# A change to a kernel

A Trainium2 kernel in raw Bass. Each change is traced through the code before it is run; then its result is given, and at the end why.

## The inputs

From the reference program:

~~~python
D_MODEL = 2048
BATCH = 1
SEQ = 512
DEPTH = 1
CHUNK = 64
D_RWKV = D_MODEL // 2
D_HGRN = D_MODEL - D_RWKV
RWKV_HEAD = 64
RWKV_HEADS = D_RWKV // RWKV_HEAD
DECAY_RANK = max(32, int(round(1.8 * D_RWKV ** 0.5 / 32)) * 32)
A_RANK = max(32, int(round(1.8 * D_RWKV ** 0.5 / 32)) * 32)
VRES_RANK = max(32, int(round(1.3 * D_RWKV ** 0.5 / 32)) * 32)
HGRN_EXPAND = 128
HGRN_HEADS = D_HGRN // HGRN_EXPAND
HGRN_HEAD_V = D_HGRN // HGRN_HEADS
RWKV_COLS = 4 * D_RWKV + DECAY_RANK + A_RANK
HGRN_COLS = 4 * D_HGRN
IN_COLS = RWKV_COLS + HGRN_COLS
ALPHA = (2 * DEPTH) ** 0.25
BETA = (8 * DEPTH) ** -0.25
LN_EPS = 1e-5
GN_EPS = 64e-5
RMS_EPS = 1e-5
LB_FLOOR = 1e-30
DEPTH_2 = 2
Q_BLOCK = 128
N_MIXERS = 2
EPS = 1e-6
A_HEADS = 16
A_NOPE = 128
A_ROPE = 64
A_QK = A_NOPE + A_ROPE
A_V = 128
A_Q_LORA = 512
A_KV_LORA = 512
A_WIDTH = A_HEADS * A_V
A_IN = A_Q_LORA + A_KV_LORA + A_ROPE + A_WIDTH
ROPE_THETA = 10000.0
B_HEADS = 8
B_HD = 128
B_V = 2 * B_HD
def setup_inputs(seed=0):
    out = dict(first_inputs(seed))
    for name, value in second_inputs(seed + 1).items():
        if name != "x":
            out[name + "_2"] = value
    return out
def setup_inputs(seed=0):
    import zlib
    import numpy as np
    out = dict(_drawn_inputs(seed))
    spreads = {}
    factors = {'w_decay_up': 8.0,
     'a0': 5.928,
     'k_k': 8.0,
     'k_a': 5.586,
     'ln_x_w': 5.898,
     'ln_x_b': 8.0,
     'g_norm_w': 4.612,
     'a_norm_2': 8.0,
     'a_q_norm_2': 8.0,
     'a_kv_norm_2': 8.0,
     'a_q_gain_2': 8.0,
     'a_k_gain_2': 8.0,
     'b_norm_2': 3.537,
     'b_q_gain_2': 6.818,
     'b_k_gain_2': 6.805,
     'b_lambda_q2_2': 11.087,
     'b_subln_2': 62.168,
     'b_lambda_k1_2': 4.473}
    for name, (base, spread) in spreads.items():
        noise = np.random.default_rng([zlib.crc32(name.encode()), seed]).standard_normal(out[name].shape)
        drawn = base * np.exp(spread * noise) if base else spread * noise
        out[name] = __import__('jax').numpy.asarray(drawn.astype(out[name].dtype))
    for name, factor in factors.items():
        out[name] = (out[name] * factor).astype(out[name].dtype)
    return out
~~~

## The kernel

This version passes the check below. Parts that the changes do not touch are left out, as marked.

~~~python
from contextlib import ExitStack
import numpy as np
import concourse.bass as bass
from concourse import mybir
ACT = mybir.ActivationFunctionType
ALU = mybir.AluOpType
AX = mybir.AxisListType
F32 = mybir.dt.float32
F32R = mybir.dt.float32r
I32 = mybir.dt.int32
P = 128
SEQ = 512
# ... lines 13 to 16 left out
CHUNK = 64
NC_R = SEQ // CHUNK
# ... lines 19 to 64 left out
LEVELS = (2, 4, 8, 16, 32)
# ... lines 66 to 111 left out
    def done(self, name, turn=0):
        return turn * self.n + (self.order.index(name) + 2)
    def mark(self, name):
        assert self.order[self.at % self.n] == name, (self.order[self.at % self.n], name)
        self.at += 1
        return self.sem
    def so_far(self, turn=0):
        return turn * self.n + (self.at % self.n + 1)
    def after(self, turns=1):
# ... lines 121 to 151 left out
def build(nc, io):
    stack = ExitStack()
    with stack:
# ... lines 155 to 163 left out
        work = [stack.enter_context(nc.psum_tensor(f"work{b}", [P, 512], F32)) for b in range(4)]
# ... lines 165 to 249 left out
        def project(pe, unit, tile, bank, parity=0):
# ... lines 251 to 414 left out
        ch = lambda text, n=NC_R: " ".join(text.format(c) for c in range(n))
# ... lines 416 to 418 left out
        RW_PE = steps("rw_pe", "AB0 AB1 AK0 AK1 Vs Ks Bs T0 " + lv("Y{0} G{0} X{0}").replace(f" G{LEVELS[-1]}", "") + " " +
                      ch("AS{0} U{0} S{0} O{0}", NC_R - 1) + " AS7 U7 O7 back")
        RW_ACT = steps("rw_act", "tz Vs Ks Bs T0 " + " ".join(f"Sd{c}" for c in range(1, NC_R - 1)) + " gsq")
        RW_DVE = steps("rw_dve", "d_v s_v bv mB0 mB1 mK0 mK1 tt1 tt2 d_z s_z zz " + lv("Y{0} T{0} X{0}").replace(f" T{LEVELS[-1]}", "") + " " +
                       ch("AS{0} U{0} S{0}", NC_R - 1) + " AS7 U7 gmean gcen gvar gvar2 " + tagged("g_") +
                       " on o1 o2 out")
        LORA_DVE = steps("lora_dve", "zero_y d s")
        lora_tanh = sem("lora_tanh")
        a2 = Arena(nc, stage2_start, nc.sbuf_usable_end)
        Y0 = 516
        y = a2.take("y", 4 * Y0)
        sh = tokens(a2.take("shifted", 4 * SEQ)[:, :], SEQ)
        ar = a2.take("ar", 2 * SEQ)[:, :].rearrange("p (c x t) -> p c x t", c=NC_R, x=2)
        b_s = a2.take("b_scaled", SEQ)
        k_s = a2.take("k_scaled", SEQ)
        nb = a2.take("tri_b", 2 * SEQ)[:, :].rearrange("p (c x t) -> p c x t", c=NC_R, x=2)
        nk = a2.take("tri_k", 2 * SEQ)[:, :].rearrange("p (c x t) -> p c x t", c=NC_R, x=2)
        v_t = a2.take("v_tok", SEQ)
        k_t = a2.take("k_tok", SEQ)
        b_t = a2.take("b_tok", SEQ)
        a_gate, log_w, k_mod, bonus, log_l, e_exc, e_inc, e_neg, kk, gate, diff, sq_k = (
            a2.take(f"rw_{n}", SEQ)[:, :] for n in ("a_gate", "log_w", "k_mod", "bonus", "log_l", "e_exc", "e_inc",
                                                    "e_neg", "kk", "gate", "diff", "sq_k"))
        wa = a2.take("wa", SEQ)
        lora_s = a2.take("lora_s", P)
        st = a2.take("state", 2 * 64)
        st_d = a2.take("state_decayed", 64)
        as_s = a2.take("as_s", 64)
        u_s = a2.take("u_s", 64)
        small = a2.take("rw_small", 7 * 8)
        ends = small[:, 48:56]
        a2b = Arena(nc, o_start + 4 * PAIRS * SEQ, stage_start)
        tri, tri_t, y_m, g_cen, g_out, g_sq, rk = (a2b.take(f"rw_{n}", SEQ)[:, :] for n in
                                                   ("tri", "tri_t", "y_m", "g_cen", "g_out", "g_sq", "rk"))
        HEADS = (slice(0, 64), slice(64, 128))
        yt = lambda j: y[:, j * Y0 + 1:j * Y0 + 1 + SEQ]
        y_prev = lambda j: y[:, j * Y0:j * Y0 + SEQ]
        R_, K_, V_, Z_ = range(4)
        mask_ar = c_rwkv[:, CR_AR:CR_AR + P].rearrange("p (x t) -> p x t", x=2)
        c32 = lambda c: slice(c * 32, (c + 1) * 32)
        c64 = lambda c: slice(c * 64, (c + 1) * 64)
        def rwkv_project(pe, p, tiles):
            for j in tiles:
                yield from project(pe, U_RWKV + 8 * p + 2 * j, T_RWKV + 4 * p + j, j)
        def rwkv_pe(pe):
            run(rwkv_project(pe, 0, (R_, K_)))
            pe.wait_ge(lora_tanh, 1)
            part = rwkv_project(pe, 0, (V_, Z_))
            for _ in rwkv_prep_pe(pe, 0):
                run(part, 8)
            run(part)
            for i in range(PAIRS - 1):
                part = rwkv_project(pe, i + 1, (R_, K_))
                for parts in rwkv_within_pe(pe, i):
                    run(part, parts)
                run(part)
                part = rwkv_project(pe, i + 1, (V_, Z_))
                for parts in rwkv_chunks_pe(pe, i, rwkv_prep_pe(pe, i + 1)):
                    run(part, parts)
                run(part)
            part = hgrn_project(pe, 0)
            for parts in rwkv_within_pe(pe, PAIRS - 1):
                run(part, parts)
            for parts in rwkv_chunks_pe(pe, PAIRS - 1, iter(())):
                run(part, parts)
            run(part)
            stage_end(pe, 2, [(RW_PE.sem, RW_PE.after(PAIRS))])
        def rwkv_prep_pe(pe, p):
            need = lambda steps, name: pe.wait_ge(steps.sem, steps.done(name, p))
            need(PR_ACT, "lora")
            pe.matmul(work[1][:, :], lora_s[RANK:P, :], wa[RANK:P, :], start=True, stop=True)
            pe.matmul(work[2][:, :], lora_s[0:RANK, :], wa[0:RANK, :], start=True, stop=True)\
              .then_inc(PR_PE.mark("lin"), 1)
            yield
            need(PR_ACT, "sq")
            for b in range(TB):
                mm = pe.matmul(work[1][:, 2 * b:2 * b + 2], sq_k[:, b * P:(b + 1) * P], head_ones[:, 0:P:64],
                               start=True, stop=True)
            mm.then_inc(PR_PE.mark("ss"), 1)
            yield
            need(PR_DVE, "rk")
            pe.matmul(work[2][:, :], head_ones, rk, start=True, stop=True).then_inc(PR_PE.mark("bonus"), 1)
            yield
            need(PR_DVE, "rsx")
            for b in range(TB):
                mm = pe.transpose(work[1][:, b * P:(b + 1) * P], sq_k[:, b * P:(b + 1) * P], ident)
            mm.then_inc(PR_PE.mark("inv"), 1)
# ... lines 506 to 512 stand in the diff
                        need(PR_DVE, "R")
                    elif half == 0:
                        need(RW_DVE, "bv")
                    hold()
                    for c in range(4 * half, 4 * half + 4):
                        for hs in HEADS:
# ... lines 519 to 526 stand in the diff
                for c in range(NC_R):
# ... lines 528 to 534 stand in the diff
                for hs in HEADS:
                    mm = pe.matmul(work[2][hs, c64(c)], tri_t[hs, c64(c)], ident[hs, hs], start=True, stop=True)
            mm.then_inc(RW_PE.mark("T0"), 1)
            yield 1
            need(RW_ACT, "T0")
            for m in LEVELS:
                if m > 2:
                    need(RW_DVE, f"T{m // 2}")
                hold()
                for c in range(NC_R):
                    for hs in HEADS:
                        mm = pe.matmul(work[0][hs, c64(c)], nb[hs, c, 0], tri[hs, c64(c)], start=True, stop=True)
                mm.then_inc(RW_PE.mark(f"Y{m}"), 1)
                yield 2
                need(RW_DVE, f"Y{m}")
                hold()
                for c in range(NC_R if m < LEVELS[-1] else 0):
                    for hs in HEADS:
                        even, _ = halves(y_m[hs, c64(c)], m)
                        mm = pe.matmul(work[1][hs, c32(c)], tri_t[hs, c64(c)], even, start=True, stop=True)
                if m < LEVELS[-1]:
                    mm.then_inc(RW_PE.mark(f"G{m}"), 1)
                for c in range(NC_R):
                    for hs in HEADS:
                        _, odd = halves(tri_t[hs, c64(c)], m)
                        mm = pe.matmul(work[2][hs, c32(c)], y_m[hs, c64(c)], odd, start=True, stop=True)
                mm.then_inc(RW_PE.mark(f"X{m}"), 1)
                yield 2
        def rwkv_chunks_pe(pe, p, prep):
            need = lambda steps, name: pe.wait_ge(steps.sem, steps.done(name, p))
# ... lines 565 to 588 stand in the diff
                    for hs in HEADS:
                        pe.matmul(work[0][hs, 128:192], b_t[hs, c64(c)], u_s[hs, :], start=True, stop=False)
                        mm = pe.matmul(work[0][hs, 128:192], k_t[hs, c64(c)], v_t[hs, c64(c)], start=False, stop=True)
                    mm.then_inc(RW_PE.mark(f"S{c}"), 1)
                for hs in HEADS:
                    if c:
                        pe.matmul(work[3][hs, c64(c)], ar[hs, c, 1], st[hs, old], start=True, stop=False)
# ... lines 596 to 602 stand in the diff
            for c in range(NC_R):
                for hs in HEADS:
                    mm = pe.matmul(work[0][hs, c64(c)], g_cen[hs, c64(c)], ident[hs, hs], start=True, stop=True)
            mm.then_inc(RW_PE.mark("back"), 1)
        def rwkv_act(act):
            act.wait_ge(LORA_DVE.sem, LORA_DVE.done("zero_y"))
            tile_done(act, U_LORA + 1)
            act.activation(yt(0), proj[3][:, :], ACT.Copy).then_inc(tile_free, 1)
            act.wait_ge(LORA_DVE.sem, LORA_DVE.done("s"))
            act.activation(wa[0:RANK, :], wa[0:RANK, :], ACT.Tanh).then_inc(lora_tanh, 1)
            def take_tiles(p, tiles):
                for j in tiles:
                    tile_done(act, U_RWKV + 8 * p + 2 * j + 1)
                    act.activation(yt(j), proj[j][:, :], ACT.Copy).then_inc(tile_free, 1)
            take_tiles(0, (R_, K_))
            act.wait_ge(lora_tanh, 1)
            run(rwkv_prep_act(act, 0))
            take_tiles(0, (V_, Z_))
            with act.Fori(0, PAIRS - 1) as i:
                rwkv_within_act(act, i)
                take_tiles(i + 1, (R_, K_))
                rwkv_chunks_act(act, i, rwkv_prep_act(act, i + 1))
                take_tiles(i + 1, (V_, Z_))
            rwkv_within_act(act, PAIRS - 1)
            rwkv_chunks_act(act, PAIRS - 1, iter(()))
            stage_end(act, 2, [(RW_ACT.sem, RW_ACT.after(PAIRS))])
        def rwkv_prep_act(act, p):
            need = lambda steps, name: act.wait_ge(steps.sem, steps.done(name, p))
            act.activation(lora_s[:, :], lora[:, bass.ds(p * P, P)], ACT.Copy).then_inc(PR_ACT.mark("lora"), 1)
            need(PR_PE, "lin")
            act.activation(a_gate, work[1][:, :], ACT.Tanh, bias=h1("a0", p), scale=0.5).then_inc(PR_ACT.mark("ta"), 1)
            act.activation(log_w, work[2][:, :], ACT.Tanh, bias=h1("w0", p), scale=0.5).then_inc(PR_ACT.mark("tw"), 1)
            yield
            need(PR_DVE, "kx")
            act.activation(sq_k, kk, ACT.Square).then_inc(PR_ACT.mark("sq"), 1)
            yield
            need(PR_DVE, "L")
            act.activation(e_inc, log_l, ACT.Exp).then_inc(PR_ACT.mark("einc"), 1)
            act.activation(e_neg, log_l, ACT.Exp, scale=-1.0).then_inc(PR_ACT.mark("eneg"), 1)
            yield
            need(PR_DVE, "Lx")
            act.activation(e_exc, e_exc, ACT.Exp).then_inc(PR_ACT.mark("eexc"), 1)
        def rwkv_within_act(act, p):
            need = lambda steps, name: act.wait_ge(steps.sem, steps.done(name, p))
            for name, dst, bank in (("Vs", v_t[:, :], 3), ("Ks", k_t[:, :], 1), ("Bs", b_t[:, :], 0), ("T0", tri, 2)):
                if name == "Vs":
                    need(RW_DVE, "s_z")
                    act.activation(gate, sh[:, Z_], ACT.Tanh, scale=0.5).then_inc(RW_ACT.mark("tz"), 1)
                need(RW_PE, name)
                act.activation(dst, work[bank][:, :], ACT.Copy).then_inc(RW_ACT.mark(name), 1)
        def rwkv_chunks_act(act, p, prep):
            need = lambda steps, name: act.wait_ge(steps.sem, steps.done(name, p))
            need(RW_DVE, f"X{LEVELS[-1]}")
            for c in range(1, NC_R - 1):
                if c in PREP_ACT_BEFORE:
                    next(prep, None)
                need(RW_DVE, f"S{c - 1}")
                old = slice((c % 2) * 64, (c % 2) * 64 + 64)
                act.activation(st_d[:, :], st[:, old], ACT.Copy, scale=ends[:, c:c + 1])\
                   .then_inc(RW_ACT.mark(f"Sd{c}"), 1)
            run(prep)
            need(RW_DVE, "gcen")
            act.activation(g_sq, g_cen, ACT.Square).then_inc(RW_ACT.mark("gsq"), 1)
        PREP_PE_AT = (1, 3, 5, 6)
        PREP_ACT_BEFORE = (1, 2, 4, 5)
        PREP_DVE_OPS = ((1, 1, 1), (1, 1, 1), (1, 1, 1), (1, 1, 1), (4, 4, 3), (1, 1, 0), (1, 1, 0), (0, 0, 0))
        def rwkv_dve(dve):
            for j in range(4):
                ins = dve.memset(y[:, j * Y0:j * Y0 + 1], 0.0)
            ins.then_inc(LORA_DVE.mark("zero_y"), 1)
            dve.wait_ge(tile_free, T_LORA + 1)
            dve.wait_ge(LORA_DVE.sem, LORA_DVE.done("zero_y"))
            dve.tensor_tensor(diff, y_prev(0), yt(0), ALU.subtract).then_inc(LORA_DVE.mark("d"), 1)
            dve.wait_ge(LORA_DVE.sem, LORA_DVE.done("d"))
            dve.scalar_tensor_tensor(wa[:, :], diff, p1("mu", 32), yt(0), ALU.mult, ALU.add)\
               .then_inc(LORA_DVE.mark("s"), 1)
            dve.wait_ge(LORA_DVE.sem, LORA_DVE.done("s"))
            run(rwkv_prep_dve(dve, 0))
            with dve.Fori(0, PAIRS - 1) as i:
                rwkv_within_dve(dve, i)
# ... lines 683 to 685 left out
            stage_end(dve, 2, [(RW_DVE.sem, RW_DVE.after(PAIRS))])
# ... lines 687 to 694 left out
        def rwkv_prep_dve(dve, p):
# ... lines 696 to 721 left out
            chain()
            done(dve.scalar_tensor_tensor(rk, sh[:, R_], p1("r_k", p), k_mod, ALU.mult, ALU.mult), "rk")
            yield
            chain()
            done(dve.tensor_tensor(e_exc, log_l, log_w, ALU.subtract), "Lx")
            yield
            need(PR_PE, "ss")
            chain()
            done(dve.tensor_scalar(work[1][:, 16:24], work[1][:, 0:8], 1e-24, None, ALU.max), "ss")
            yield
            yield from rsqrt_steps(dve, PR_DVE, p, work[1][:, 16:32], small[:, 16:24], small[:, 40:48], small[:, 8:16])
            chain()
            done(dve.tensor_copy(tokens(sq_k, 64), spread(small[:, 8:16], 8, 64)), "rsx")
            yield
            need(PR_ACT, "eneg")
            chain()
            done(dve.tensor_tensor(k_s[:, :], k_mod, e_neg, ALU.mult), "K")
            yield
            need(PR_PE, "inv")
            chain()
            done(dve.tensor_tensor(kk, kk, work[1][:, :], ALU.mult), "kkn")
            yield
            chain()
            done(dve.tensor_tensor(a_gate, kk, a_gate, ALU.mult), "kka")
            yield
            chain()
            done(dve.tensor_tensor(b_s[:, :], a_gate, e_neg, ALU.mult), "B")
            yield
            need(PR_ACT, "eexc")
            done(dve.tensor_copy(ends, tokens(e_inc, 64)[:, :, 63]), "ends")
            done(dve.scalar_tensor_tensor(ar[:, :, 0, :], tokens(kk, 64), -1.0, tokens(e_exc, 64),
                                          ALU.mult, ALU.mult), "A")
            done(dve.tensor_tensor(ar[:, :, 1, :], tokens(sh[:, R_], 64), tokens(e_inc, 64), ALU.mult), "R")
        def rwkv_within_dve(dve, p):
            need = lambda steps, name: dve.wait_ge(steps.sem, steps.done(name, p))
            chain = lambda: dve.wait_ge(RW_DVE.sem, RW_DVE.so_far(p))
            done = lambda ins, name: ins.then_inc(RW_DVE.mark(name), 1)
            dve.wait_ge(PR_DVE.sem, PR_DVE.after(p + 1))
            run(shift(dve, p, V_, RW_DVE, "v"))
            need(PR_PE, "bonus")
            chain()
            done(dve.tensor_tensor(bonus, sh[:, V_], work[2][:, :], ALU.mult), "bv")
            for name, dst, banks in (("B", nb, (3, 1)), ("K", nk, (0, 2))):
                for half in range(2):
                    need(RW_PE, f"A{name}{half}")
                    done(dve.tensor_tensor(dst[:, 4 * half:4 * half + 4],
                                           work[banks[half]][:, :].rearrange("p (c x t) -> p c x t", c=4, x=2),
                                           mask_ar.unsqueeze(1).to_broadcast([P, 4, 2, 64]), ALU.mult),
                         f"m{name}{half}")
            chain()
            done(dve.tensor_tensor(tokens(tri_t, 64), nb[:, :, 0, :],
                                   repeat(c_rwkv[:, CR_PAIR:CR_PAIR + 64], NC_R), ALU.mult), "tt1")
            chain()
            done(dve.tensor_tensor(tokens(tri_t, 64), tokens(tri_t, 64),
                                   repeat(c_rwkv[:, CR_EYE:CR_EYE + 64], NC_R), ALU.add), "tt2")
            run(shift(dve, p, Z_, RW_DVE, "z"))
            need(RW_ACT, "tz")
            done(dve.scalar_tensor_tensor(gate, gate, 1.0, sh[:, Z_], ALU.add, ALU.mult), "zz")
            for n, m in enumerate(LEVELS):
                need(RW_PE, f"Y{m}")
                chain()
                done(dve.tensor_tensor(tokens(y_m, 64), tokens(work[0][:, :], 64),
                                       repeat(c_rwkv[:, CR_LEVEL + 64 * n:CR_LEVEL + 64 * (n + 1)], NC_R), ALU.mult),
                     f"Y{m}")
                if m < LEVELS[-1]:
                    need(RW_PE, f"G{m}")
                    even, _ = halves(tri, m)
                    chain()
                    done(dve.tensor_tensor(even, even, work[1][:, 0:SEQ // 2].rearrange("p (x m) -> p x m", m=m),
                                           ALU.add), f"T{m}")
                need(RW_PE, f"X{m}")
                _, odd = halves(tri_t, m)
                chain()
                done(dve.tensor_tensor(odd, odd, work[2][:, 0:SEQ // 2].rearrange("p (x m) -> p x m", m=m),
                                       ALU.add), f"X{m}")
        def rwkv_chunks_dve(dve, p, prep):
            need = lambda steps, name: dve.wait_ge(steps.sem, steps.done(name, p))
            chain = lambda: dve.wait_ge(RW_DVE.sem, RW_DVE.so_far(p))
            done = lambda ins, name: ins.then_inc(RW_DVE.mark(name), 1)
            need(RW_ACT, "T0")
            for c in range(NC_R):
                need(RW_PE, f"AS{c}")
                chain()
                done(dve.tensor_copy(as_s[:, :], work[0][:, 0:64]), f"AS{c}")
                run(prep, PREP_DVE_OPS[c][0])
                need(RW_PE, f"U{c}")
                if c:
                    need(RW_PE, f"O{c - 1}")
                done(dve.tensor_copy(u_s[:, :], work[0][:, 64:128]), f"U{c}")
                run(prep, PREP_DVE_OPS[c][1])
                if c == NC_R - 1:
                    break
                need(RW_PE, f"S{c}")
                new = slice(((c + 1) % 2) * 64, ((c + 1) % 2) * 64 + 64)
                if c == 0:
                    done(dve.tensor_scalar(st[:, new], work[0][:, 128:192], ends[:, 0:1], None, ALU.mult), f"S{c}")
                else:
                    need(RW_ACT, f"Sd{c}")
                    need(RW_PE, f"O{c - 1}")
                    done(dve.scalar_tensor_tensor(st[:, new], work[0][:, 128:192], ends[:, c:c + 1], st_d[:, :],
                                                  ALU.mult, ALU.add), f"S{c}")
                run(prep, PREP_DVE_OPS[c][2])
            run(prep, 1)
            need(RW_PE, f"O{NC_R - 1}")
            chain()
            done(dve.tensor_reduce(small[:, 24:32], tokens(work[3][:, :], 64), AX.X, ALU.add), "gmean")
            chain()
            done(dve.scalar_tensor_tensor(tokens(g_cen, 64), spread(small[:, 24:32], NC_R, 64), -1.0 / 64,
                                          tokens(work[3][:, :], 64), ALU.mult, ALU.add), "gcen")
            need(RW_ACT, "gsq")
            done(dve.tensor_reduce(small[:, 24:32], tokens(g_sq, 64), AX.X, ALU.add), "gvar")
            chain()
            done(dve.tensor_scalar(work[3][:, 0:8], small[:, 24:32], 1.0 / 64, GN_EPS, ALU.mult, ALU.add), "gvar2")
            rsqrt(dve, RW_DVE, p, work[3][:, 0:16], small[:, 24:32], small[:, 40:48], small[:, 32:40], "g_")
            chain()
            done(dve.tensor_tensor(tokens(g_cen, 64), tokens(g_cen, 64), spread(small[:, 32:40], NC_R, 64), ALU.mult),
                 "on")
            run(prep)
            need(RW_PE, "back")
            done(dve.tensor_scalar(g_out, work[0][:, :], p1("gn_w", p), p1("gn_b", p), ALU.mult, ALU.add), "o1")
            chain()
            done(dve.tensor_tensor(g_out, g_out, bonus, ALU.add), "o2")
            chain()
            done(dve.scalar_tensor_tensor(mix_v[:, bass.ds(p, 1), :].rearrange("p a t -> p (a t)"), g_out, 0.5, gate,
                                          ALU.mult, ALU.mult), "out")
        class OutStage:
            def __init__(self, tag, number, unit, tile, source, o_hi, o_lo):
                self.number, self.unit, self.tile = number, unit, tile
                self.source, self.o_hi, self.o_lo = source, o_hi, o_lo
                self.hi = steps(f"{tag}_hi_act", " ".join(f"hi{k}" for k in range(KB)))
                self.lo = steps(f"{tag}_lo_dve", " ".join(f"lo{k}" for k in range(KB)))
                self.sum = sem(f"{tag}_sum")
        def out_half(pe, st_, i, j, h):
            unit, tile = st_.unit + 8 * i + 4 * h + j, st_.tile + 4 * i + j
            pe.wait_ge(w_split, PIECES * (RAW_SLOTS + unit + 1))
            if h == 0:
                pe.wait_ge(tile_free, tile - 3)
            s = (st_.unit + j) % SPLIT_SLOTS
            for k in range(UNIT_KB):
                b = h * UNIT_KB + k
                pe.wait_ge(st_.lo.sem, st_.lo.done(f"lo{b}"))
                mm = multiply(pe, proj[(st_.tile + j + 3) % 4][:, :], hi_v[:, s, k], lo_v[:, s, k],
                              st_.o_hi[:, b], st_.o_lo[:, b], b == 0, b == KB - 1)
                if k == UNIT_KB - 1:
                    mm.then_inc(w_used, 1)
                yield
        def out_first_halves(pe, st_):
            for j in range(4):
                yield from out_half(pe, st_, 0, j, 0)
        def out_last_unit(st_, i, j):
            return st_.unit + 8 * i + 4 + j
        def out_weights(sp, st_, w):
            with sp.Fori(0, KB // 4) as i:
                for h in range(2):
                    for j in range(4):
                        slot = (st_.unit + j) % RAW_SLOTS
                        load_unit(sp, st_.unit + 8 * i + 4 * h + j, slot,
                                  [(raw_v[:, slot, 4 * q:4 * q + 4],
                                    w[k:k + 512, bass.ds((4 * i + j) * P, P)].rearrange("(k p) c -> p k c", p=P))
                                   for q, k in ((0, 1024 * h), (1, 1024 * h + 512))])
        def out_split_act(act, st_, blocks):
            for k in blocks:
                act.activation(st_.o_hi[:, k], st_.source[:, k], ACT.Copy).then_inc(st_.hi.mark(f"hi{k}"), 1)
        def out_split_dve(dve, st_, blocks):
            for k in blocks:
                dve.wait_ge(st_.hi.sem, st_.hi.done(f"hi{k}"))
                dve.tensor_tensor(st_.o_lo[:, k], st_.source[:, k], st_.o_hi[:, k].bitcast(F32),
# ... lines 889 to 940 left out
        def hgrn_mix_pe(pe, h):
# ... lines 942 to 949 left out
            for c in range(TB):
                cs = slice(c * P, (c + 1) * P)
# ... lines 952 to 965 left out
            for c in range(TB - 1):
                cs = slice(c * P, (c + 1) * P)
# ... lines 968 to 971 left out
            for c in range(TB):
                cs = slice(c * P, (c + 1) * P)
                if c:
                    need(HG_DVE, f"S{c}")
# ... lines 976 to 1054 left out
        def hgrn_mix_dve(dve, h):
# ... lines 1056 to 1120 left out
            for c in range(1, TB):
# ... lines 1122 to 1125 left out
                else:
# ... lines 1127 to 1129 left out
                    done(dve.scalar_tensor_tensor(new, hst[:, ((c - 1) % 2) * P:((c - 1) % 2) * P + P],
                                                  t[6][:, c * P - 1:c * P], kv, ALU.mult, ALU.add), f"S{c}")
# ... lines 1132 to 1147 left out
        def row_sums(pe, bank, row, block, left=None, first=True, last=True):
# ... lines 1149 to 1377 left out
            done(dve.tensor_tensor(n_small[:, 16:20], md, md, ALU.mult), "mm")
# ... lines 1379 to 1536 left out
        MA_PE = steps("mla_pe", "rot rows sums vt0 inv0 inv1 vt1 " + piped("S{0}", "T{0}", "V{0}"))
# ... lines 1538 to 1651 left out
        def mla_heads_pe(pe, p):
            need = lambda steps, name: pe.wait_ge(steps.sem, steps.done(name, p))
            yield 4
            for k in pipe:
                if k < HB:
                    h, b = k // TB, k % TB
                    qs = slice(b * P, (b + 1) * P)
# ... lines 1659 to 1666 left out
                    multiply(pe, work[k % 2][:, :], qr_hi[:, qs], qr_lo[:, qs], kr_hi[h], kr_lo[h], False, True)\
                        .then_inc(MA_PE.mark(f"S{k}"), 1)
# ... lines 1669 to 1671 left out
                if 1 <= k <= HB:
# ... lines 1673 to 1675 left out
                    for c in range(TB):
                        cs = slice(c * P, (c + 1) * P)
                        mm = pe.transpose(work[2 + (k - 1) % 2][:, cs], m_p[(k - 1) % 2][:, cs], ident)
                    mm.then_inc(MA_PE.mark(f"T{k - 1}"), 1)
                if k >= 2:
                    need(MA_ACT, f"pT{k - 2}")
                    h = (k - 2) // TB
                    for c in range(TB):
                        cs = slice(c * P, (c + 1) * P)
# ... lines 1685 to 1697 left out
        def mla_heads_act(act, p):
# ... lines 1699 to 1713 left out
            for h in range(2):
                hs = HEADS[h]
# ... lines 1716 to 1718 left out
                high(kr_hi[h][hs, :], m_kr[hs, :], f"hkr{h}")
# ... lines 1720 to 1731 left out
        def mla_dve(dve):
            take_q_and_k(dve, 0)
            for h in range(2):
                for part in (kr_hi[h], kr_lo[h]):
                    dve.memset(part[HEADS[1 - h], :].bitcast(F32), 0.0).then_inc(kr_zeroed, 1)
# ... lines 1737 to 1755 left out
        def mla_heads_dve(dve, p, take_next):
# ... lines 1757 to 1782 left out
            low_k_rope = lambda h: low(kr_lo[h][HEADS[h], :], m_kr[HEADS[h], :], kr_hi[h][HEADS[h], :],
# ... lines 1784 to 1787 left out
            for h in range(2):
                hs = HEADS[h]
# ... lines 1790 to 1792 left out
                done(dve.tensor_tensor(m_kr[hs, :], k_rope[hs, :], work[2 + h][hs, :], ALU.mult), f"kr{h}")
# ... lines 1794 to 1796 left out
            for k in pipe:
# ... lines 1798 to 1805 left out
                if k < HB:
                    need(MA_PE, f"S{k}")
# ... lines 1808 to 1976 left out
        def diff_heads_pe(pe, p):
            need = lambda steps, name: pe.wait_ge(steps.sem, steps.done(name, p))
            for k in dpipe:
                if k < TB:
                    qs = slice(k * P, (k + 1) * P)
                    for c, x in enumerate("ab"):
# ... lines 1983 to 1987 left out
                        multiply(pe, work[c][:, :], dq_hi[c][:, qs], dq_lo[c][:, qs], dk_hi[c][:, :], dk_lo[c][:, :],
                                 True, True).then_inc(DI_PE.mark(f"S{x}{k}"), 1)
                    yield 3
                if 1 <= k <= TB:
# ... lines 1992 to 1994 left out
                    for c in range(TB):
                        cs = slice(c * P, (c + 1) * P)
# ... lines 1997 to 2126 left out
        def diff_heads_dve(dve, p, before_scores=lambda: None):
# ... lines 2128 to 2167 left out
            for k in dpipe:
# ... lines 2169 to 2181 left out
                if k < TB:
                    for c, x in enumerate("ab"):
                        need(DI_PE, f"S{x}{k}")
# ... lines 2185 to 2325 left out
~~~

## The check

Each version is built for the chip and then run in the instruction-level simulator with its race detector on. The run must end, and the outputs must be finite and agree with the reference within bounds. A version can fail by a data race, a semaphore race, a deadlock, NaN or inf, wrong values, a read of memory that it has not written, or a refusal by the build. The simulator fills memory that was never written with NaN and refuses most reads of bytes that still belong to an earlier tile.

## Change 1, to the kernel above

~~~diff
--- before.py
+++ after.py
@@ -506,7 +506,7 @@
         def rwkv_within_pe(pe, p):
             need = lambda steps, name: pe.wait_ge(steps.sem, steps.done(name, p))
             hold = lambda: pe.sem_inc(pe_waited, 1)
-            yield 3
+            yield 8
             for name, left, banks in (("AB", b_s, (3, 1)), ("AK", k_s, (0, 2))):
                 for half in range(2):
                     if name == "AB":
@@ -519,8 +519,7 @@
                             mm = pe.matmul(work[banks[half]][hs, (c % 4) * P:(c % 4 + 1) * P],
                                            left[hs, c * 64:(c + 1) * 64], ar[hs, c], start=True, stop=True)
                     mm.then_inc(RW_PE.mark(f"{name}{half}"), 1)
-                    yield 1
-            yield 1
+            yield 3
             for name, src, bank, free in (("Vs", sh[:, V_], 3, "mB0"), ("Ks", k_s, 1, "mB1"), ("Bs", b_s, 0, "mK0")):
                 need(RW_DVE, free)
                 hold()
@@ -528,7 +527,6 @@
                     for hs in HEADS:
                         mm = pe.matmul(work[bank][hs, c64(c)], src[hs, c64(c)], ident[hs, hs], start=True, stop=True)
                 mm.then_inc(RW_PE.mark(name), 1)
-                yield 1
             need(RW_DVE, "tt2")
             hold()
             for c in range(NC_R):
@@ -565,24 +563,24 @@
             hold = lambda: pe.sem_inc(pe_waited, 1)
             need(RW_DVE, f"X{LEVELS[-1]}")
             for c in range(NC_R):
+                old = slice((c % 2) * 64, (c % 2) * 64 + 64)
+                hold()
+                for hs in HEADS:
+                    mm = pe.matmul(work[0][hs, 0:64], nk[hs, c, 0], v_t[hs, c64(c)], start=True, stop=(c == 0))
+                if c:
+                    need(RW_DVE, f"S{c - 1}")
+                    for hs in HEADS:
+                        mm = pe.matmul(work[0][hs, 0:64], ar[hs, c, 0], st[hs, old], start=False, stop=True)
+                mm.then_inc(RW_PE.mark(f"AS{c}"), 1)
                 if c in PREP_PE_AT:
                     next(prep, None)
-                old = slice((c % 2) * 64, (c % 2) * 64 + 64)
-                if c:
-                    need(RW_DVE, f"S{c - 1}")
-                hold()
-                for hs in HEADS:
-                    if c:
-                        pe.matmul(work[0][hs, 0:64], ar[hs, c, 0], st[hs, old], start=True, stop=False)
-                    mm = pe.matmul(work[0][hs, 0:64], nk[hs, c, 0], v_t[hs, c64(c)], start=(c == 0), stop=True)
-                mm.then_inc(RW_PE.mark(f"AS{c}"), 1)
                 yield 1
                 need(RW_DVE, f"AS{c}")
                 hold()
                 for hs in HEADS:
                     mm = pe.matmul(work[0][hs, 64:128], tri_t[hs, c64(c)], as_s[hs, :], start=True, stop=True)
                 mm.then_inc(RW_PE.mark(f"U{c}"), 1)
-                yield 1
+                yield 2
                 need(RW_DVE, f"U{c}")
                 hold()
                 if c < NC_R - 1:
@@ -596,7 +594,6 @@
                     pe.matmul(work[3][hs, c64(c)], nb[hs, c, 1], u_s[hs, :], start=(c == 0), stop=False)
                     mm = pe.matmul(work[3][hs, c64(c)], nk[hs, c, 1], v_t[hs, c64(c)], start=False, stop=True)
                 mm.then_inc(RW_PE.mark(f"O{c}"), 1)
-                yield 1
             yield 8
             need(RW_DVE, "on")
             hold()
~~~

### Trace

1. Hunks in the diff's order.
- `rwkv_within_pe`: the first `yield 3` becomes `yield 8`. This is the amount of `project` work run before the AB/AK matmuls (proj banks, weight semaphores).
- Same function: the `yield 1` after each AB/AK half goes, and the closing `yield 1` becomes `yield 3`.
- Same function: the `yield 1` after each of Vs, Ks, Bs goes.
- `rwkv_chunks_pe`: AS{c} in work[0] columns 0:64 is split. The `nk`/`v_t` matmul comes first with `start=True`, and the `ar`/`st` matmul second with `start=False`. `need(RW_DVE, f"S{c - 1}")` moves between them, and `hold()` moves ahead of both.
- Same: `next(prep, None)` moves behind the AS{c} increment.
- Same: `yield 1` after U becomes `yield 2`, and the `yield 1` after O goes.

2. First hunks: can eight early project pieces stall? In `rwkv_pe`, pair i runs `rwkv_project(pe, i + 1, (R_, K_))` inside `rwkv_within_pe`. ACT freed the pair-i R and K tiles with `take_tiles(i, (R_, K_))` before entering `rwkv_within_act(act, i)`. For the last pair the part is `hgrn_project`, whose body is left out, as is `project` itself. `run(part)` drains whatever remains, so the total work is unchanged. Nothing printed makes the earlier pieces depend on AB0.

3. Removed yields around Vs, Ks, Bs: is an ordering wait lost with them? Each transpose keeps `need(RW_DVE, free)` with mB0, mB1 or mK0 for banks 3, 1, 0, and T0 keeps `need(RW_DVE, "tt2")` for bank 2, which follows mK1 on the DVE. A yield carries no wait for these banks. This closes.

4. AS arithmetic. At c=0, `start=True, stop=(c == 0)` gives a complete product. At c=3, `nk` opens with `start=True` on partitions 0-63, then 64-127; the two `ar` matmuls then add with `start=False`. The Trainium skill's PSUM page says a first matmul clears the written bits of the whole bank on the quadrants it writes, and a later one without the flag adds where the bit is set. Between the opening and closing matmuls PE issues only a wait, and the two heads lie in different quadrants. So the sum holds. The clear also reaches columns 64:192, but U{c-1} and S{c-1} were finished groups by then, and data is not erased. At c=7 it is the same.

5. Are the operands there? `nk[hs, c, 0]` and `v_t` were complete before the loop: `need(RW_DVE, X32)` follows mK1, and v_t was already available through ACT's Vs, covered by `need(RW_ACT, "T0")`. `st[hs, old]` is still read behind the S{c-1} wait. Columns 0:64 were last read by the DVE copy AS{c-1}, and PE waited for that before U{c-1}. The exact bytes are safe.

6. The bank itself is the next question. Who else touches work[0] when the early `nk` matmul issues? Take c=1. PE order in trip 0 is AS0, wait DVE AS0, U0, wait DVE U0, S0 into `work[0][hs, 128:192]` with increment S0, O0 into work[3], increment O0. Then trip 1 runs `hold()` and the `nk` matmul into `work[0][hs, 0:64]`. The last DVE event PE has waited on is U0.

7. On the DVE, after U0 comes `run(prep, 1)`, then `need(RW_PE, "S0")`, then `dve.tensor_scalar(st[:, new], work[0][:, 128:192], ends[:, 0:1], ...)`, which increments RW_DVE S0. That read of work[0], all 128 partitions, becomes legal once PE's S0 lands. PE goes on through O0 to the `nk` matmul with no wait in between. The old text had `need(RW_DVE, f"S{c - 1}")` ahead of every AS write; the new one has it only ahead of the second half.

8. Does another wait order the pair? `hold()` is `pe.sem_inc(pe_waited, 1)`, an increment by PE, which holds back nothing on PE. For c=4 the DVE S3 also needs `Sd3` and `O2`; neither makes PE wait. O3 is issued before AS4, but S3 does not wait for O3, and O3's completion says nothing of the DVE. `next(prep)` and the yields now stand after AS. At c=7 the same pair is S6 against AS7. So seven times per pair, a PE write of columns 0:64 and a DVE read of columns 128:192 in one 2 KiB bank and the same quadrants are unordered. The PSUM page states that TensorE and VectorE in one bank and quadrant collide even at disjoint columns, and asks for a guard by bank.

9. Prep move: does it deadlock? At c=1, `lin` now follows AS1, which needs DVE S0. ACT sits in prep waiting for `lin`, but S0 at c=0 needs no Sd. The DVE runs two prep steps before S0; the second could matter only if it needed `ta`, and those lines are left out. At c=6, `inv` follows AS6, which needs S5. The final prep block writes `ar`, so it cannot be the 28th step, ahead of the wait for O7. Hence kkn is step 26 or later, after DVE AS6, and `inv` follows PE's AS6 mark. This shows no cycle in the printed lines.

10. Removed `yield 1` after O and the larger yield after U: these move only project pieces. In trip c they lie before the U wait, so the gap between S and the next `nk` matmul becomes shorter. That makes the overlap of step 8 more likely.

11. Weighing. Values stay right in arithmetic, and no cycle is seen. The certain fault is the missing order between DVE's read of work[0] in S{c-1} and PE's `nk` write in the same bank. It occurs first at c=1 of the first pair, on every schedule as an unordered pair. The forecast is a data race of the PSUM bank kind; the remaining doubt is whether the detector judges by bank or by bytes.

Verdict before the run: it fails with a data race (chance of passing: 16 in 100).

### Result

The version failed with a data race.

~~~text
PsumBankConflict: PSUM bank conflict (core 0): DVE READ(work0) and the earlier PE WRITE(work0) both use PSUM bank 4, partitions 0-31, and nothing orders them: the earlier instruction is PE instruction #755 and engine DVE is only synchronized with PE instructions through #750.
Prior Instruction I-2545 :  PE Matmult out=[dt.float32@work0_set:[[512, 64], [1, 64]]] in=[dt.float32@v_tok_73_set+64:[[512, 64], [1, 64]], dt.float32@tri_k_72_set+128:[[1024, 64], [1, 64]]] start_tensor_calc=True stop_tensor_calc=False tile_size=(64, 64) tile_position=(0, 0) 
Current Instruction I-15106 : DVE TensorScalarPtr wait:S[rw_pe]>=R[DVE_tmp_15103] out=[dt.float32@state_90_set+64:[[128, 128], [1, 64]]] in=[dt.float32@work0_set+128:[[512, 128], [1, 64]], dt.float32@rw_small_94_set+48:[[56, 128], [1, 1]]] op0=AluOpType.mult reverse0=False op1=AluOpType.bypass reverse1=False apply_transpose=False is_tensor_scalar_addr=False is_scalar_tensor_tensor=False is_tensor_tensor_scan=False negate_second_output=False  update:S[rw_dve]++1
~~~

## Trying a fix

Steps 6 to 8 found it: PE #755 is AS1's opening `nk` write, and the DVE read of work0+128 is S0, which has waited for PE only through #750. The S wait must precede `hold()` and `nk`, since one wait there covers every trip.

~~~diff
--- before.py
+++ after.py
@@ -565,9 +565,10 @@
             for c in range(NC_R):
                 old = slice((c % 2) * 64, (c % 2) * 64 + 64)
+                if c:
+                    need(RW_DVE, f"S{c - 1}")
                 hold()
                 for hs in HEADS:
                     mm = pe.matmul(work[0][hs, 0:64], nk[hs, c, 0], v_t[hs, c64(c)], start=True, stop=(c == 0))
                 if c:
-                    need(RW_DVE, f"S{c - 1}")
                     for hs in HEADS:
                         mm = pe.matmul(work[0][hs, 0:64], ar[hs, c, 0], st[hs, old], start=False, stop=True)
~~~

Each `nk` write now follows the DVE increment S{c-1}, attached to the read that collided, and S0 depends on nothing after AS1, so no cycle arises. The new product order, the later prep calls and the changed yields stay. Semaphore counts are untouched. The remaining risk is a second fault in the left-out `project`, `hgrn_project` or early DVE prep steps that this race hid; the printed order makes that unlikely. Chance of passing: 88 in 100.

The patched version passed the check.

The run confirms, in the simulator and not on a chip, that the patched order is free of the race and of a deadlock. The patch cures the fault. It gives up issuing `nk` ahead of the S wait; a bank that the DVE is not reading could keep that. "covers every trip" and "Each `nk` write" go too far: `if c:` skips c=0, whose AS0 has no earlier S in its pair. "must precede `hold()`" also goes too far: the race needs the wait only ahead of the `nk` matmuls.

## Why change 1 failed

The deciding rule, in the PSUM page of the Trainium skill as in the message, is bank by quadrant: columns 0:64 and 128:192 of `work[0]` are disjoint but share one bank. Before the change, `need(RW_DVE, f"S{c - 1}")` preceded both AS matmuls from c=1 on.

A chip can be harmed where the accesses overlap: the PSUM page measured error 1004 and wrong reads for such pairs. This kernel on a chip: not run.

The trace in hindsight. The forecast was right, and steps 6 to 8 decided it. In step 7 the words "every AS write" go too far, since the old wait stood under `if c:` and AS0 had none. The recount of seven unordered S/AS pairs (c=1 to 7) holds.

The count in step 9, kkn at "step 26 or later", fits `PREP_DVE_OPS`, whose entries sum to 27 before the extra `run(prep, 1)`. It rests, however, on assuming that `ar` is not overwritten early; what step 9 says of `ta` rests on left-out prep lines. Step 2 rests on the left-out body of `project`.

The result settles the doubt of step 11: the detector judges by bank and partitions. The patched version keeps the order of the two AS products, the moved prep and the yields, and together these do not deadlock in the simulator.

To carry over. When a matmul is hoisted above a wait for another engine, check whether that wait also kept the engine's reads and writes of other columns of the same PSUM bank and quadrants apart from the write, and not only whether the matmul's own operands are ready.
